# A change to a kernel

A Trainium2 kernel in raw Bass. Each change is traced through the code before it is run; then its result is given, and at the end why.

## The inputs

From the reference program:

~~~python
D_MODEL = 1024
BATCH = 1
SEQ = 512
DEPTH = 2
DEC_BATCH = 8
DEC_SEQ = 8
PAST_LEN = 2048
PAGE_SIZE = 128
MIX = D_MODEL
N_MIXERS = 4
GROUP_W = MIX // N_MIXERS
HEAD_DIM = 64
HEADS = GROUP_W // HEAD_DIM
CHUNK = 128
ROPE_BASE = 10000.0
FORGET_BIAS = 3.0
MOE_GROUPS = 4
EXPERTS_PER_GROUP = 4
N_EXPERTS = MOE_GROUPS * EXPERTS_PER_GROUP
TOP_K_IN_GROUP = 2
D_EXPERT = D_MODEL // 4
ALPHA = (2 * DEPTH) ** 0.25
BETA = (8 * DEPTH) ** -0.25
LN_EPS = 1e-5
RMS_EPS = 1e-6
COL_NAMES = ('a_u', 'a_v', 'b_q', 'b_k', 'b_v', 'b_g', 'c_q', 'c_k', 'c_v', 'c_o', 'c_i', 'c_f', 'd_q', 'd_k', 'd_v', 'd_f')
COL_WIDTHS = (GROUP_W,) * 10 + (HEADS, HEADS) + (GROUP_W,) * 3 + (HEADS,)
D_IN = sum(COL_WIDTHS)
VALUE_COLS = ('b_v', 'c_v', 'd_v')
kernel_name = 'hymba_style_hybrid_decoder_step'
~~~

The reference program's inputs, by name, type and shape:

~~~text
x_prompt: float32 [1, 512, 1024]
x_sample: float32 [8, 8, 1024]
cache_k: float32 [2, 160, 128, 4, 64]
cache_v: float32 [2, 160, 128, 4, 64]
cache_logf: float32 [2, 160, 128, 4]
page_table: int32 [8, 16]
state_ret: float32 [2, 8, 4, 64, 64]
state_mlstm_c: float32 [2, 8, 4, 64, 64]
state_mlstm_n: float32 [2, 8, 4, 64]
state_mlstm_m: float32 [2, 8, 4]
w_in: float32 [2, 1024, 3340]
b_in: float32 [2, 3340]
w_s: float32 [2, 4, 128, 128]
b_s: float32 [2, 4, 128]
g_mix: float32 [2, 1024]
w_out: float32 [2, 1024, 1024]
ln1_g: float32 [2, 1024]
ln1_b: float32 [2, 1024]
w_rg: float32 [2, 1024, 4]
b_rg: float32 [2, 4]
w_re: float32 [2, 4, 1024, 4]
b_re: float32 [2, 4, 4]
w1: float32 [2, 16, 1024, 256]
w3: float32 [2, 16, 1024, 256]
w2: float32 [2, 16, 256, 1024]
ln2_g: float32 [2, 1024]
ln2_b: float32 [2, 1024]
~~~

## The kernel

This version passes the check below. Parts that the changes do not touch are left out, as marked.

~~~python
import numpy as np
from contextlib import ExitStack
import concourse.bass as bass
from concourse import mybir
from concourse.alu_op_type import AluOpType as ALU
F32 = mybir.dt.float32
U32 = mybir.dt.uint32
I32 = mybir.dt.int32
ACT = mybir.ActivationFunctionType
AX = mybir.AxisListType
P = 128
D_MODEL = 1024
SEQ = 512
DEPTH = 2
DEC_BATCH = 8
DEC_SEQ = 8
PAST_LEN = 2048
PAGE_SIZE = 128
N_PAGES = PAST_LEN // PAGE_SIZE
N_POOL = (5 * DEC_BATCH * N_PAGES) // 4
HEADS = 4
HD = 64
GW = HEADS * HD
PAIRS = HEADS // 2
EXPERTS = 16
GROUPS = 4
D_EXPERT = D_MODEL // 4
ALPHA = (2 * DEPTH) ** 0.25
LN_EPS = 1e-5
RMS_EPS = 1e-6
SCALE = HD ** -0.5
KD = D_MODEL // P
NT = SEQ // P + 1
NP = NT - 1
NS = DEC_BATCH * DEC_SEQ
TOK = SEQ + NS
TOP_K = 2
BLOCK = P
MORE = TOP_K * TOK // (BLOCK + 1)
MORE_PER_EXPERT = -(-TOK // BLOCK) - 1
N_BLOCKS = EXPERTS + MORE
assert MORE % 2 == 0
KPP = PAST_LEN // P
RPP = PAGE_SIZE // KPP
BP = DEC_BATCH // 2
NEG = -1e30
RESET = -3e38
# ... lines 48 to 53 left out
D_IN = _at
SLAB = 512
N_SLABS = -(-D_IN // SLAB)
SLAB_ORDER = (0, 1, 5, 6, 2, 3, 4)
assert sorted(SLAB_ORDER) == list(range(N_SLABS))
UNITS = [(at, t) for t in range(NT) for at in range(2)] + [(at, t) for at in range(2, N_SLABS) for t in range(NT)]
UNIT_NO = {u: i for i, u in enumerate(UNITS)}
EARLY = 3
MERGED = ("a_u", "b_q", "c_q", "d_q")
PER_LAYER = {
# ... lines 64 to 81 left out
def make_tables():
# ... lines 83 to 91 left out
    def put(name, a):
        a = np.asarray(a, np.float64)
        a = a.reshape(a.shape[0], -1)
        full = np.zeros((P, a.shape[1]), f)
        full[:a.shape[0]] = a.astype(f)
        parts.append((name, full))
    put("ident", np.eye(P))
    put("sub_row", (i % RPP)[:, None])
    put("ones", np.ones((P, P)))
    put("upper", s <= t)
    put("after", s > t)
    put("neg_t", np.where(s <= t, 0.0, NEG))
# ... lines 104 to 137 left out
    put("c_dec_s", np.tile(np.exp(log_g * DEC_SEQ), (P, 1)))
# ... lines 139 to 145 left out
    put("rank", np.tile(np.arange(GROUPS, 0, -1), (P, 1)))
    put("before", s < t)
    e = np.arange(EXPERTS)
    put("first_row", np.tile(e * BLOCK, (P, 1)))
    put("more_row", np.tile(EXPERTS * BLOCK - BLOCK - e * BLOCK, (P, 1)))
    put("count", np.tile(np.arange(MORE), (P, 1)))
    put("experts", np.tile(e, (P, 1)))
# ... lines 153 to 157 left out
TABLE_COLS, TABLES = make_tables()
FIRST_TABLES = P + 1
class Due:
    def __init__(self):
        self.n = {}
    def __call__(self, sem, k=1):
        self.n[sem.name] = self.n.get(sem.name, 0) + k
        return self.n[sem.name]
def counted(layer):
    def upto(sem, n):
        return layer * PER_LAYER[sem.name] + n
    return upto
def b3(ap, n):
    return ap.unsqueeze(2).to_broadcast([ap.shape[0], ap.shape[1], n])
def rep(ap, n):
    return ap.unsqueeze(1).to_broadcast([ap.shape[0], n, ap.shape[1]])
def decoder(nc, d):
    ctx = ExitStack()
    with ctx:
        def sb(name, shape, dt=F32):
            return ctx.enter_context(nc.sbuf_tensor(name, shape, dt))
        moe_signals = []
        def sig(name):
            return ctx.enter_context(nc.semaphore(name))
        def moe_sig(name):
            moe_signals.append(sig(name))
            return moe_signals[-1]
        tab = sb("tab", [P, TABLES.shape[1]])
        def T(name, n=P):
            at, w = TABLE_COLS[name]
            return tab[0:n, at:at + w]
# ... lines 189 to 210 left out
        expert_rows = nc.dram_tensor("expert_rows", (N_BLOCKS * BLOCK, D_MODEL), F32, kind="Internal").ap()
        ps = ctx.enter_context(nc.psum_tensor("ps", [P, 8, SLAB], F32))
        zt = z[:, :].rearrange("p (t c) -> p t c", t=NT)
        xTv = xT[:, :].rearrange("p (k n) -> p k n", k=KD)
        def Z(t, name, n=P, w=GW):
            c = COLS[name]
            return zt[0:n, t, c:c + w]
        def Zall(name, w=GW):
            c = COLS[name]
            return zt[:, :, c:c + w]
        cut = [0]
        def stat(w):
            cut[0] += w
            assert cut[0] <= 600, cut[0]
            return small[:, cut[0] - w:cut[0]]
        def carve(tensor, start, *dims):
            n = int(np.prod(dims))
            v = tensor[:, start:start + n]
            if len(dims) == 2:
                v = v.rearrange("p (a b) -> p a b", b=dims[1])
            if len(dims) == 3:
                v = v.rearrange("p (a b c) -> p a b c", b=dims[1], c=dims[2])
            return v
# ... lines 234 to 260 left out
        NK = KPP + 1
        HQ = HEADS * DEC_SEQ
# ... lines 263 to 284 left out
        def rview(*dims):
            n = int(np.prod(dims))
            r_at[0] += n
            assert r_at[0] <= 2000
            return carve(moe_small, r_at[0] - n, *dims)
# ... lines 290 to 305 left out
        CACHE_STEPS = 8 * (DEC_BATCH + 1)
        B_STEPS, C_STEPS, D_STEPS = (1, 1, 1), (1, 1, 2, 1), (1, 1)
        MT, BC, NEW = 260, 388, 420
        CU = HEADS * (HD + 1)
        rows = [P] * NP + [NS]
        tiles = range(NT)
        s_tab = ctx.enter_context(nc.semaphore("tables_loaded"))
        s_rest = ctx.enter_context(nc.semaphore("more_tables_loaded"))
        s_slab = ctx.enter_context(nc.semaphore("first_slab_in"))
        s_x0 = ctx.enter_context(nc.semaphore("tokens_loaded"))
        s_fill = ctx.enter_context(nc.semaphore("expert_in_filled"))
        with nc.Block() as block:
            @block.sync
            def _(sp):
                sp.dma_start(tab[:, 0:FIRST_TABLES], d["tables"][:, 0:FIRST_TABLES]).then_inc(s_tab, 16)
                for i in range(N_PAGES):
                    sp.dma_start(pages[i * RPP:(i + 1) * RPP, :],
                                 d["page_table"][:, i:i + 1].rearrange("b o -> o b").to_broadcast([RPP, DEC_BATCH]),
                                 allow_slow_non_contiguous=True).then_inc(s_tab, 16)
                sp.dma_start(x[:, 0:NP, :], d["x_prompt"].rearrange("o (t p) n -> p (o t) n", p=P)).then_inc(s_x0, 16)
                sp.dma_start(x[0:NS, NP, :], d["x_sample"].rearrange("b s n -> (b s) n")).then_inc(s_x0, 16)
                sp.dma_start(slab[0][:, :, :], d["w_in"][0].rearrange("(k p) c -> p k c", p=P)[:, :, 0:SLAB]).then_inc(s_slab, 16)
                sp.dma_start(tab[:, FIRST_TABLES:], d["tables"][:, FIRST_TABLES:]).then_inc(s_rest, 16)
                sp.wait_ge(s_x0, 32)
            @block.vector
            def _(dve):
                dve.memset(zero[:, :], 0.0)
                dve.memset(x[NS:P, NP, :], 0.0)
                dve.memset(zt[NS:P, NP, :], 0.0)
                dve.wait_ge(s_tab, 16 * (1 + N_PAGES))
                dve.tensor_scalar(idx_f[:, :], pages[:, :], float(RPP), T("sub_row"), ALU.mult, ALU.add)
# ... lines 337 to 361 left out
        b_sc = sig("b_sc")
        b_sw = sig("b_sw")
# ... lines 364 to 477 left out
        k_in = [ctx.enter_context(nc.semaphore(f"k_gathered{i}")) for i in range(2)]
        v_in = ctx.enter_context(nc.semaphore("v_gathered"))
        l_in = ctx.enter_context(nc.semaphore("logf_gathered"))
        x_sent = ctx.enter_context(nc.semaphore("tokens_sent"))
        y_back = [ctx.enter_context(nc.semaphore(f"outputs_back{t}")) for t in range(NT)]
# ... lines 483 to 517 left out
        def v4(ap):
            return ap.rearrange("p t (h e) -> p t h e", h=HEADS)
        def th(ap, a=NT):
            return ap.rearrange("p (t h) -> p t h", t=a)
        def over_e(ap4, n=HD):
            return ap4.unsqueeze(3).to_broadcast([*ap4.shape, n])
        def heads(ap, w=HD):
            return ap.rearrange("p (h e) -> p h e", e=w)
        def by_par(ap):
            return ap.rearrange("p (b a) e -> p a b e", a=2)
# ... lines 528 to 530 left out
            def load_slab(of, at):
                g = SLAB_ORDER[at]
                w = min(SLAB, D_IN - g * SLAB)
                w_in_l = d["w_in"][of:of + 1].rearrange("o (k p) c -> p (o k) c", p=P)
                sp.dma_start(slab[at % 3][:, :, 0:w], w_in_l[:, :, g * SLAB:g * SLAB + w]).then_inc(w_slab[at % 3], 16)
            def load_bias(of):
                l = slice(of, of + 1)
                sp.dma_start(vbuf[:, 0:D_IN], d["b_in"][l, :].to_broadcast([P, D_IN])).then_inc(bias_in, 16)
                sp.dma_start(ws_nat, d["w_s"][l].rearrange("o h t s -> t (o h) s")).then_inc(ws_n, 16)
            def load_small(of):
                l = slice(of, of + 1)
                ws_l = d["w_s"][l].rearrange("o h t s -> t (o h) s")
                bs_l = d["b_s"][l].rearrange("o h t -> t (o h)")
                for b in range(DEC_BATCH):
                    at = slice(b * DEC_SEQ, (b + 1) * DEC_SEQ)
                    sp.dma_start(ws8[at], ws_l[0:DEC_SEQ, :, 0:DEC_SEQ]).then_inc(gate_in, 16)
                    sp.dma_start(bss[at, :], bs_l[0:DEC_SEQ, :], allow_slow_non_contiguous=True).then_inc(gate_in, 16)
                    sp.dma_start(mp_s[at, :], d["state_mlstm_m"][l, b, :].to_broadcast([DEC_SEQ, HEADS])).then_inc(gate_in, 16)
                sp.dma_start(bs[:, :], bs_l, allow_slow_non_contiguous=True).then_inc(gate_in, 16)
                sp.dma_start(gmix[:, :], d["g_mix"][l].rearrange("o (k p) -> p (o k)", p=P),
                             allow_slow_non_contiguous=True).then_inc(gate_in, 16)
# ... lines 552 to 599 left out
            def load_w13(e, s):
                sp.dma_start(w13[s][:, 0], d["w1"][e].rearrange("o (p k) f -> p (o k) f", p=P)).then_inc(w13_in[s], 16)
                sp.dma_start(w13[s][:, 1], d["w3"][e].rearrange("o (p k) f -> p (o k) f", p=P)).then_inc(w13_in[s], 16)
            def load_w2(e, s):
                sp.dma_start(w2[s], d["w2"][e].rearrange("o (p f) n -> p (o f) n", p=P)).then_inc(w2_in[s], 16)
            def expert_of(k):
                return bass.ds(layer * EXPERTS + sp.value_load(plan[0:1, bass.ds(k, 1)], min_val=0, max_val=EXPERTS - 1), 1)
# ... lines 607 to 656 left out
            def gather(to, table, b, sem):
                pool.indirect_dma_start(to, None, table, bass.IndirectOffsetOnAxis(idx_u[:, b:b + 1], 0)).then_inc(sem, 16)
            pool.wait_ge(idx_set, upto(idx_set, 2))
            def gather_keys(b, half):
                w = KPP * GW // 2
                pool.indirect_dma_start(kbuf[:, half * w:(half + 1) * w], None, ck,
                                        bass.IndirectOffsetOnAxis(idx_k[:, half, b:b + 1], 0)).then_inc(k_in[half], 16)
# ... lines 664 to 694 left out
        def scalar_layer(act, layer, due, own):
            L, upto = slice(layer, layer + 1), counted(layer)
            def link(ins):
                ins.then_inc(chain_a, 1)
                act.wait_ge(chain_a, own(chain_a))
            def f(out, in_, fn, **kw):
                return nc.scalar.activation(out, in_, fn, **kw)
            def root(out, in_, eps, scale, sem):
                f(out, in_, ACT.Sqrt, scale=scale, bias=eps).then_inc(sem, 1)
            def store(out, in_, **kw):
                act.dma_start(out, in_, **kw).then_inc(stored, 16)
                own(stored, 16)
            def take_turned(of, t):
                for i in (2 * t, 2 * t + 1):
                    act.wait_ge(xT_ps, counted(of)(xT_ps, i + 1))
                    f(xTv[:, 4 * (i % 2):4 * (i % 2) + 4, t * P:t * P + rows[t]], ps[:, 4 + i % 3, 0:4 * rows[t]].rearrange("p (k n) -> p k n", k=4),
                      ACT.Copy).then_inc(xT_sb, 1)
# ... lines 712 to 735 left out
            def copy_scores(j):
                act.wait_ge(e_row, upto(e_row, 8 * j + 8))
                if j >= 2:
                    act.wait_ge(e_s, upto(e_s, j - 1))
                f(srow[j % 2], ps[:, 1, :], ACT.Copy).then_inc(e_rsb, 1)
# ... lines 741 to 755 left out
            def cache_steps(n):
                for _ in range(n):
                    cache_step(next(steps))
            for t in tiles:
                n = rows[t]
                act.wait_ge(b_T, upto(b_T, t + 1))
                src = ps[:, 4, 0:4 * n].rearrange("p (a n) -> p a n", a=4)
                f(qkT[:, 0:2, 0:n], src[:, 0:2], ACT.Copy).then_inc(b_Tsb, 1)
                f(qkT[:, 2:4, 0:n], src[:, 2:4], ACT.Copy, scale=SCALE).then_inc(b_Tsb, 1)
                cache_steps(sum(B_STEPS) + (HEADS if t == NP else 0))
                if t == 1:
                    f(Zall("c_o"), Zall("c_o"), ACT.Sigmoid).then_inc(sigm_done, 1)
                if t == NP - 1:
                    act.wait_ge(b_state, upto(b_state, NP))
                    for par in range(2):
                        store(d["ret_prompt"][L].rearrange("o a (pr r) d e -> r d (o a pr) e", r=2)[par],
                              ret[par * HD:(par + 1) * HD])
            for t in tiles:
                n = rows[t]
                act.wait_ge(c_T, upto(c_T, t + 1))
                src = ps[:, 4, 0:4 * n].rearrange("p (a n) -> p a n", a=4)
                f(qkT[:, 0:2, 0:n], src[:, 0:2], ACT.Copy).then_inc(c_Tsb, 1)
                f(qkT[:, 2:4, 0:n], src[:, 2:4], ACT.Copy, scale=SCALE).then_inc(c_Tsb, 1)
                if t > 0:
                    act.wait_ge(c_up, upto(c_up, t))
                else:
                    act.wait_ge(c_free, upto(c_free, 1))
                f(vx[0:n, :, 0:HD], heads(Z(t, "c_v", n)), ACT.Copy).then_inc(c_vx, 1)
                cache_steps(C_STEPS[0])
                act.wait_ge(c_t, upto(c_t, t + 1))
                for h in range(HEADS):
                    c = t * HEADS + h
                    f(wexp[0:n, h, 0:n], wexp[0:n, h, 0:n], ACT.Exp, bias=gi[0:n, c:c + 1]).then_inc(c_w, 1)
                cache_steps(C_STEPS[1])
                act.wait_ge(c_mt, upto(c_mt, t + 1))
                f(we[0:n], wx[0:n], ACT.Exp).then_inc(c_exps, 1)
                act.wait_ge(c_gin, upto(c_gin, t + 1))
                f(ge[0:n], gx[0:n], ACT.Exp).then_inc(c_gs, 1)
                cache_steps(C_STEPS[2] + (C_STEPS[3] if t < NP else 1 + HEADS))
                if t == NP - 1:
                    act.wait_ge(c_cd, upto(c_cd, NP))
                    for par in range(2):
                        at = slice(par * HD, (par + 1) * HD)
                        store(d["mlstm_c_prompt"][L].rearrange("o a (pr r) d e -> r d (o a pr) e", r=2)[par],
                              mem[at, :, 0:HD])
                        store(d["mlstm_n_prompt"][L].rearrange("o a (pr r) d -> r d (o a pr)", r=2)[par],
                              mem[at, :, HD:HD + 1].rearrange("p a b -> p (a b)"), allow_slow_non_contiguous=True)
                    store(d["mlstm_m_prompt"][L].rearrange("o a h -> (o a) h"), mp_p[0:1, :])
            act.wait_ge(c_cd, upto(c_cd, NT))
            store(d["mlstm_m_sample"][L].rearrange("o b h -> (o b) h"), mp_s[0:NS:DEC_SEQ, :])
            cache_steps(1)
            for t in range(NP):
                act.wait_ge(d_T, upto(d_T, t + 1))
                src = ps[:, 4 + 2 * (t % 2), :].rearrange("p (a n) -> p a n", a=4)
                f(qTa[:, :, t * P:(t + 1) * P], src[:, 0:2], ACT.Copy, scale=SCALE).then_inc(d_Tsb, 1)
                f(kTa[:, :, t * P:(t + 1) * P], src[:, 2:4], ACT.Copy).then_inc(d_Tsb, 1)
                if t % 2:
                    cache_steps(1)
            cache_steps(1)
            act.wait_ge(rs_out, upto(rs_out, 16 * DEC_BATCH))
            for m in range(NP * HEADS + 1):
# ... lines 817 to 834 left out
            def layer_norm(t):
                n = rows[t]
                act.wait_ge(o_var, due(o_var))
                root(lnr[0:n, 0:1], lnmv[0:n, 1:2], T("ln_eps", n), 1.0, o_rstd)
# ... lines 839 to 857 left out
            def load_block(k, s):
                act.dma_start(xg[s], expert_rows[bass.ds(k * BLOCK, BLOCK), :]).then_inc(xg_in[s], 16)
            def turn_block(k2, s):
                for hf in range(2):
                    act.wait_ge(xgT_ps, k2 + (hf + 1))
                    f(xgT[s][:, 4 * hf:4 * hf + 4, :], ps[:, hf, :].rearrange("p (k n) -> p k n", k=4), ACT.Copy).then_inc(xgT_sb, 1)
            def act_gate(k, s, more, turn):
                if more:
                    load_block(k + 2, s)
                act.wait_ge(h_ps, k * 2 + 1)
                f(sil[s], ps[:, 2 + s, 0:2 * BLOCK], ACT.Silu).then_inc(sil_sb, 1)
                if turn:
                    turn_block(k * 2 + 2, 1 - s)
            def act_out(stored_, k, s):
                act.wait_ge(y_ps, k + 1)
                act.wait_ge(y_out[s], stored_)
                f(yo[s][:, SLAB:], ps[:, 5 + 2 * s, :], ACT.Copy).then_inc(y_sb, 1)
                act.wait_ge(y_sb, k * 2 + 5)
                act.dma_start(expert_rows[bass.ds(k * BLOCK, BLOCK), :], yo[s]).then_inc(y_out[s], 16)
# ... lines 877 to 908 left out
        def vector_layer(dve, layer, due, own):
            L, upto = slice(layer, layer + 1), counted(layer)
            V = nc.vector
            def link(ins, sem=None):
                sem = sem or chain_v
                ins.then_inc(sem, 1)
                dve.wait_ge(sem, own(sem))
            def tt(out, a, b, op):
                return V.tensor_tensor(out, a, b, op)
# ... lines 918 to 922 left out
            def key_terms():
                dve.wait_ge(e_cumps, upto(e_cumps, 1))
                link(V.tensor_copy(sfx[:, :, KPP - 1, :], ps[:, 5, 0:DEC_BATCH * HEADS].rearrange("p (b h) -> p b h", h=HEADS)), e_cumsb)
                for k in range(KPP - 2, -1, -1):
                    link(tt(sfx[:, :, k, :], sfx[:, :, k + 1, :], lfg[:, :, k + 1, :], ALU.add))
            def add_bias(of, i):
                at, t = UNITS[i]
                g, n = SLAB_ORDER[at], rows[t]
                w = min(SLAB, D_IN - g * SLAB)
                dve.wait_ge(z_ps, counted(of)(z_ps, i + 1))
                if t < NP:
                    tt(zt[0:n, t, g * SLAB:g * SLAB + w], ps[0:n, i % 4, 0:w], vbuf[0:n, g * SLAB:g * SLAB + w],
                       ALU.add).then_inc(z_sb, 1)
                else:
                    c, hw = g * SLAB, w // 2
                    tt(zt[0:NS, NP, c:c + hw], ps[0:NS, i % 4, 0:hw], vbuf[0:NS, c:c + hw], ALU.add)
                    tt(zt[0:NS, NP, c + hw:c + w], ps[NS:P, i % 4, 0:hw], vbuf[NS:P, c + hw:c + w], ALU.add).then_inc(z_sb, 1)
            for i, (at, t) in enumerate(UNITS):
# ... lines 941 to 983 left out
                if at == 3:
# ... lines 985 to 988 left out
                    dve.wait_ge(ws_ps, upto(ws_ps, 1))
                    tt(wsT[:, :, :], ps[:, 7, :].rearrange("p (h t) -> p h t", h=HEADS), rep(T("upper"), HEADS), ALU.mult).then_inc(ws_sb, 1)
                    dve.wait_ge(ws_ps, upto(ws_ps, 2))
                    V.tensor_copy(wsTs[:, :, :], ps[0:NS, 6, 0:GW].rearrange("p (h t) -> p h t", h=HEADS)).then_inc(ws_sb, 1)
# ... lines 993 to 1029 left out
            def sample_queries(name):
                link(V.tensor_copy(qd2[0:NS].rearrange("p h (r e) -> p h r e", r=2),
                                   heads(Z(NP, name, NS)).unsqueeze(2).to_broadcast([NS, HEADS, 2, HD])), qm_q)
                dve.wait_ge(qm_ps, due(qm_ps))
                for bp in range(BP):
                    m = tt(qm[:, bp], ps[:, 4, 0:GW].rearrange("p (h n) -> p h n", h=HEADS),
                           rep(T("seq_of")[:, bp * NS:(bp + 1) * NS], HEADS), ALU.mult)
                m.then_inc(qm_sb, 1)
            def sample_keys(w):
                for h in range(HEADS):
                    if h > 0:
                        dve.wait_ge(km_used, due(km_used))
                    tt(km[0:NS], rep(kd[0:NS, h * HD:(h + 1) * HD], DEC_BATCH), b3(T("in_seq", NS), HD), ALU.mult).then_inc(km_sb, 1)
                    cache_steps(1)
                due(km_used)
                dve.wait_ge(km_used, own(km_used, HEADS))
            def finish_sequence(i):
                dve.wait_ge(e_pv, upto(e_pv, i + 1))
                link(V.reciprocal(prec[:, 0:1], ps[:, 3, GW:GW + 1]))
                V.scalar_tensor_tensor(ym[:, i], ps[:, 3, 0:GW], prec[:, 0:1], T("own_head"), ALU.mult, ALU.mult).then_inc(e_ym, 1)
            def cache_step(u):
# ... lines 1051 to 1053 left out
                X = xs[i % 2]
                if g == 1:
# ... lines 1056 to 1059 left out
                    S = ps[:, 2, :].rearrange("p (k h t) -> p (k h) t", h=HEADS, t=DEC_SEQ)
# ... lines 1061 to 1078 left out
            def cache_steps(n):
                for _ in range(n):
                    cache_step(next(steps))
            for t in tiles:
                n, samp = rows[t], t == NP
                sfx_ = "_s" if samp else ""
                kdec = b3(T("k_dec" + sfx_, n), HD)
                link(tt(heads(kd[0:n]), heads(Z(t, "b_k", n)), kdec, ALU.mult), b_kd)
                cache_steps(B_STEPS[0])
                if samp:
                    sample_queries("b_q")
                dve.wait_ge(b_sc, upto(b_sc, t + 1))
# ... lines 1091 to 1094 left out
                yb = heads(Z(t, "b_q", n))
                if not samp:
                    link(tt(by_par(mix[0:n, :, 0:HD]), ps[0:n, 6:8, 0:2 * HD].rearrange("p a (b e) -> p a b e", b=2),
                            T("q_dec", n).rearrange("p (a b) -> p a b", a=2).unsqueeze(3).to_broadcast([n, 2, 2, HD]), ALU.mult))
                else:
                    link(tt(mix[0:n, :, 0:HD], heads(ps[0:n, 6, 0:GW]), b3(T("q_dec_s", n), HD), ALU.mult))
                link(tt(yb, heads(ps[0:n, 4, 0:GW]), mix[0:n, :, 0:HD], ALU.add))
                if not samp:
                    link(tt(ret[:, :, :], ret[:, :, :], b3(T("c_dec"), HD), ALU.mult))
                    dve.wait_ge(b_up, upto(b_up, t + 1))
                    for par in range(2):
                        at = slice(par * HD, (par + 1) * HD)
                        m = tt(ret[at], ret[at], ps[at, 5, 0:4 * HD].rearrange("p (a b) -> p a b", a=2)[:, :, par * HD:(par + 1) * HD], ALU.add)
                    link(m, b_state)
                else:
                    sample_keys("b")
                    link(tt(rs, rs, T("c_dec_s").unsqueeze(1).unsqueeze(3).to_broadcast([P, BP, HEADS, HD]), ALU.mult))
                    link(tt(rs.rearrange("p (x a) h e -> p x (a h e)", x=2), rs.rearrange("p (x a) h e -> p x (a h e)", x=2), ps[:, 4:6, :], ALU.add), b_state)
                cache_steps(B_STEPS[2])
            V.memset(vx[:, :, HD:HD + 1], 1.0).then_inc(c_free, 1)
            dve.wait_ge(c_free, upto(c_free, 1))
            for t in tiles:
                n, samp = rows[t], t == NP
                sfx_ = "_s" if samp else ""
                mp = mp_s if samp else mp_p
                g_t, b_t = [a[0:n, t * HEADS:(t + 1) * HEADS] for a in (gi, cum)]
                link(V.scalar_tensor_tensor(gp[0:n], mp[0:n], T("start" + sfx_, n), g_t, ALU.add, ALU.max))
                tt(diag[0:n, :, 0:n], rep(T("ident", n)[:, 0:n], HEADS), b3(gp[0:n], n), ALU.mult).then_inc(c_dg, 1)
                cache_steps(C_STEPS[0])
                if samp:
                    sample_queries("c_q")
                dve.wait_ge(c_row, upto(c_row, t + 1))
                mr = mrow_flat[0:n, 0:HEADS * n]
                link(V.tensor_tensor_scan(mr, T("reset" + sfx_, n), ps[0:n, 5, 0:HEADS * n], 0.0, ALU.add, ALU.max))
                mr = mr.rearrange("p (h n) -> p h n", h=HEADS)
                tt(wexp[0:n, :, 0:n], rep(T("neg_ts" if samp else "neg_t", n), HEADS), mr, ALU.subtract).then_inc(c_t, 1)
                link(tt(diag[0:n, :, 0:n], rep(T("ident", n)[:, 0:n], HEADS), mr, ALU.mult))
                link(V.tensor_reduce(mcol[0:n], diag[0:n, :, 0:n], AX.X, ALU.add))
                tt(wx[0:n, 0:HEADS], mp[0:n], mcol[0:n], ALU.subtract)
                V.tensor_copy(mtb[0:n, HEADS:], b_t)
                link(tt(mtb[0:n, 0:HEADS], b_t, mcol[0:n], ALU.add))
                link(V.tensor_scalar(wx[0:n, HEADS:], mtb[0:n, 0:HEADS], -1.0, None, ALU.mult), c_mt)
                cache_steps(C_STEPS[1])
                dve.wait_ge(c_last, upto(c_last, t + 1))
                link(V.tensor_copy(lastv[0:n], ps[0:n, 5, 0:2 * HEADS]))
                link(tt(lastv[0:n, HEADS:], lastv[0:n, HEADS:], lastv[0:n, 0:HEADS], ALU.subtract))
                tt(gx[0:n, 0:HEADS], g_t, lastv[0:n, HEADS:], ALU.add)
                link(tt(gx[0:n, HEADS:], mp[0:n], lastv[0:n, HEADS:], ALU.add), c_gin)
                V.tensor_copy(mp[0:n], lastv[0:n, 0:HEADS])
                dve.wait_ge(c_gs, upto(c_gs, t + 1))
                link(V.scalar_tensor_tensor(heads(kd[0:n]), heads(Z(t, "c_k", n)), SCALE, b3(ge[0:n, 0:HEADS], HD), ALU.mult, ALU.mult), c_kd)
                dve.wait_ge(c_sc, upto(c_sc, t + 1))
                dve.wait_ge(c_w, upto(c_w, HEADS * (t + 1)))
                tt(sw[0:n, :, 0:n].rearrange("p (a b) n -> p a b n", a=2), ps[0:n, 6:8, 0:2 * n].rearrange("p a (b n) -> p a b n", b=2),
                   by_par(wexp[0:n, :, 0:n]), ALU.mult).then_inc(c_sw, 1)
                cache_steps(C_STEPS[2])
                dve.wait_ge(c_out, upto(c_out, t + 1))
                dve.wait_ge(c_exps, upto(c_exps, t + 1))
                wst = b3(we[0:n, 0:HEADS], HD + 1)
                if not samp:
                    link(tt(by_par(mix[0:n]), ps[0:n, 6:8, 0:2 * (HD + 1)].rearrange("p a (b e) -> p a b e", b=2), by_par(wst), ALU.mult))
                else:
                    link(tt(mix[0:n], heads(ps[0:n, 6, 0:HEADS * (HD + 1)], HD + 1), wst, ALU.mult))
                link(tt(mix[0:n], heads(ps[0:n, 4, 0:HEADS * (HD + 1)], HD + 1), mix[0:n], ALU.add))
                dcol = mix[0:n, :, HD:HD + 1].rearrange("p h o -> p (h o)")
                link(V.scalar_tensor_tensor(den[0:n], dcol, -1.0, we[0:n, HEADS:], ALU.mult, ALU.max))
                link(tt(den[0:n], den[0:n], dcol, ALU.max))
                link(V.reciprocal(rden[0:n], den[0:n]))
                link(tt(heads(Z(t, "c_q", n)), mix[0:n, :, 0:HD], b3(rden[0:n], HD), ALU.mult))
                if not samp:
                    for par in range(2):
                        at = slice(par * HD, (par + 1) * HD)
# ... lines 1167 to 1174 left out
                else:
# ... lines 1176 to 1182 left out
                    link(m, c_cd)
                cache_steps(C_STEPS[3] if t < NP else 1)
            cache_steps(1)
            cache_steps(2)
# ... lines 1187 to 1197 left out
            def d_finish(c):
                dve.wait_ge(d_o, upto(d_o, HEADS * (c + 1)))
                dve.wait_ge(d_exp, upto(d_exp, HEADS * (c + 1)))
                at = slice(c * HEADS, (c + 1) * HEADS)
                link(V.reciprocal(drec[:, at], rsum[:, at]))
                tt(heads(Z(c, "d_q")), heads(ps[:, 7, 0:GW]), b3(drec[:, at], HD), ALU.mult).then_inc(d_y, 1)
# ... lines 1204 to 1229 left out
            def head_norm(a):
                y = v4(Zall(MERGED[a]))
                link(tt(y, y, over_e(th(n_sum[:, a * NT * HEADS:(a + 1) * NT * HEADS])), ALU.mult))
# ... lines 1233 to 1254 left out
            def layer_norm(t, gcol_, src):
                n = rows[t]
                X = src[0:n, t, :]
# ... lines 1258 to 1284 left out
            NR = GROUPS + EXPERTS
            tt(rt[:, 0:NP, :], ps[:, 7, 0:NP * NR].rearrange("p (t c) -> p t c", t=NP), rep(br, NP), ALU.add)
            link(tt(rt[0:NS, NP, :], ps[0:NS, 7, NP * NR:NT * NR], br[0:NS], ALU.add))
            def first_max(v, vmax, hot):
                link(V.tensor_reduce(vmax, v, AX.X, ALU.max))
                link(tt(hot, v, over(vmax), ALU.is_equal))
                link(tt(hot, hot, rank, ALU.mult))
                link(V.tensor_reduce(r_m, hot, AX.X, ALU.max))
                link(tt(hot, hot, over(r_m), ALU.is_equal))
            def over(v):
                return b3(v, 4)
# ... lines 1296 to 1351 left out
            def dve_gate(k, s):
                dve.wait_ge(sil_sb, k + 1)
                tt(sil[s], sil[s], ps[:, 2 + s, 2 * BLOCK:], ALU.mult).then_inc(hT_sb, 1)
            def dve_turn(k, s):
                dve.wait_ge(h_ps, k * 2 + 2)
                V.tensor_copy(hT[s].rearrange("p a n -> p (a n)"), ps[:, 2 + s, 0:2 * BLOCK]).then_inc(hT_sb, 1)
            def dve_out(k, i, s):
                dve.wait_ge(y_ps, k + 1)
                dve.wait_ge((y_out0, y_out1)[s], i * 16 + 16)
                V.tensor_copy(yo[s][:, 0:SLAB], ps[:, 4 + 2 * s, :]).then_inc(y_sb, 1)
# ... lines 1362 to 1376 left out
            def combine(t):
                n = rows[t]
                dve.wait_ge(y_init, upto(y_init, t + 1))
                dve.wait_ge(y_back[t], upto(y_back[t], 16 * TOP_K))
                link(V.scalar_tensor_tensor(x[0:n, t, :], yg[0:n, t, 0, :], r_w1[0:n, t:t + 1], x[0:n, t, :], ALU.mult, ALU.add))
                link(V.scalar_tensor_tensor(x[0:n, t, :], yg[0:n, t, 1, :], r_w2[0:n, t:t + 1], x[0:n, t, :], ALU.mult, ALU.add,
                                            accum_out=n_st[0:n, t, 0:1]))
                link(V.tensor_scalar(n_st[0:n, t, 1:2], n_st[0:n, t, 0:1], -1.0 / D_MODEL, None, ALU.mult), n_mean)
                V.scalar_tensor_tensor(yg[0:n, t, 0, :], x[0:n, t, :], n_st[0:n, t, 1:2], kbuf[0:n, 2 * D_MODEL:3 * D_MODEL], ALU.add, ALU.mult)
            def rescale(t):
                n = rows[t]
                dve.wait_ge(n_std, upto(n_std, t + 1))
                link(V.reciprocal(n_st[0:n, t, 3:4], n_st[0:n, t, 3:4]))
                V.scalar_tensor_tensor(x[0:n, t, :], yg[0:n, t, 0, :], n_st[0:n, t, 3:4], kbuf[0:n, 3 * D_MODEL:4 * D_MODEL], ALU.mult, ALU.add).then_inc(n_done, 1)
# ... lines 1391 to 1398 left out
        def tensor_layer(pe, layer, due):
            L, upto = slice(layer, layer + 1), counted(layer)
            mm = nc.tensor.matmul
            tr = nc.tensor.transpose
            idn = T("ident")
            def turn_x(t, base):
                n = rows[t]
                for hf in range(2):
                    i = 2 * t + hf
                    if i >= 3:
                        pe.wait_ge(xT_sb, upto(xT_sb, base + i - 2))
                    for k in range(4):
                        c = (4 * hf + k) * P
                        m = tr(ps[:, 4 + i % 3, k * n:(k + 1) * n], x[0:n, t, c:c + P], idn[0:n, 0:n])
                    m.then_inc(xT_ps, 1)
            if layer == 0:
# ... lines 1415 to 1420 left out
            def turn_qk(t, q, k, bank, sem):
                n = rows[t]
                for a, name in enumerate((q, q, k, k)):
                    c = COLS[name] + a % 2 * P
                    m = tr(ps[:, bank, a * n:(a + 1) * n], zt[0:n, t, c:c + P], idn[0:n, 0:n])
                m.then_inc(sem, 1)
            def forget_sums():
                pe.wait_ge(gate_sb, upto(gate_sb, 1))
                for t in tiles:
                    n = rows[t]
                    lfd = lambda c: th(lf)[0:n, c, HEADS:]
                    for c in range(t if t < NP else 0):
                        mm(ps[0:n, 7, 2 * P + t * HEADS:2 * P + (t + 1) * HEADS], T("ones"), lfd(c), start=(c == 0), stop=False)
                    m = mm(ps[0:n, 7, 2 * P + t * HEADS:2 * P + (t + 1) * HEADS], T("upper" if t < NP else "upper_s", n), lfd(t), start=(t in (0, NP)), stop=True)
                m.then_inc(d_cum, 1)
                turn_qk(NP, "d_q", "d_k", 4, e_T)
            def later_gates():
                pe.wait_ge(e_tot, upto(e_tot, 1))
                mm(ps[:, 5, 0:DEC_BATCH * HEADS], T("after"), sufp, start=True, stop=True).then_inc(e_cumps, 1)
            for i, (at, t) in enumerate(UNITS):
                n, g = rows[t], SLAB_ORDER[at]
                w = min(SLAB, D_IN - g * SLAB)
                if at == 3 and t == 0:
                    pe.wait_ge(ws_n, upto(ws_n, 16))
                    for h in range(HEADS):
                        m = tr(ps[:, 7, h * P:(h + 1) * P], ws_nat[:, h, :], idn)
                    m.then_inc(ws_ps, 1)
                    pe.wait_ge(ws_s8, upto(ws_s8, 1))
                    for h in range(HEADS):
                        m = tr(ps[0:NS, 6, h * NS:(h + 1) * NS], ws_exp[0:NS, h, :], idn[0:NS, 0:NS])
                    m.then_inc(ws_ps, 1)
                if at == 5 and t == 0:
                    pe.wait_ge(ws_sb, upto(ws_sb, 2))
                    pe.wait_ge(f_gates, upto(f_gates, 1))
                    for t_ in tiles:
                        n_ = rows[t_]
                        m = mm(ps[0:n_, 7, t_ * HEADS:(t_ + 1) * HEADS], T("upper" if t_ < NP else "upper_s", n_), th(lf)[0:n_, t_, 0:HEADS], start=True, stop=True)
                    m.then_inc(gate_ps, 1)
                    pe.wait_ge(va_ready, upto(va_ready, 1))
# ... lines 1460 to 1490 left out
            def scores(t, sem):
                n = rows[t]
                for pair in range(PAIRS):
                    for par in range(2):
                        at = slice(par * HD, (par + 1) * HD)
                        m = mm(ps[0:n, 6 + par, pair * n:(pair + 1) * n], qkT[at, 2 + pair, 0:n], qkT[at, pair, 0:n], start=True, stop=True)
                m.then_inc(sem, 1)
            def sample_queries():
                pe.wait_ge(qm_q, due(qm_q))
                for h in range(HEADS):
                    m = tr(ps[:, 4, h * NS:(h + 1) * NS], qd2[0:NS, h, :], idn[0:NS, 0:NS])
                m.then_inc(qm_ps, 1)
            def mixed(t, state, sstate, w, val, sem):
                n = rows[t]
                if t == NP:
                    pe.wait_ge(qm_sb, due(qm_sb))
                    pe.wait_ge(s_in, upto(s_in, 16 * 3 * DEC_BATCH))
                for h in range(HEADS):
                    m = mm(ps[0:n, 4, h * w:(h + 1) * w], sw[0:n, h % 2 * 2 + h // 2, 0:n], val(h), start=True, stop=True)
                if t < NP:
                    for pair in range(PAIRS):
                        for par in range(2):
                            at = slice(par * HD, (par + 1) * HD)
                            m = mm(ps[0:n, 6 + par, pair * w:(pair + 1) * w], qkT[at, pair, 0:n], state[at, pair, :], start=True, stop=True)
                else:
                    for h in range(HEADS):
                        for bp in range(BP):
                            m = mm(ps[0:n, 6, h * w:(h + 1) * w], qm[:, bp, h, :], sstate[:, bp, h, :], start=(bp == 0), stop=(bp == BP - 1))
                m.then_inc(sem, 1)
            def sample_update(w, val, place):
                for h in range(HEADS):
                    pe.wait_ge(km_sb, due(km_sb))
                    for bp in range(BP):
                        m = mm(place(bp, h), km[0:NS, 2 * bp:2 * bp + 2, :].rearrange("p a b -> p (a b)"), val(h), start=True, stop=True)
                    m.then_inc(km_used, 1)
                    cache_steps(1)
            pe.wait_ge(rope_done, upto(rope_done, 1))
            pe.wait_ge(gate_sb, upto(gate_sb, 1))
            pe.wait_ge(e_Tsb, upto(e_Tsb, 1 + 2 * PAIRS))
            pe.wait_ge(e_cumsb, upto(e_cumsb, 1))
            kv = kbuf[:, :].rearrange("p (k c) -> p k c", k=KPP)
            vv = vbuf[:, :].rearrange("p (k c) -> p k c", k=KPP)
            def cache_scores(u):
                r, pair, j = u // 2 % 4, u % 2, u // 8
                pe.wait_ge(e_ksb, upto(e_ksb, u + 1))
                if u % 8 == 0 and j >= 1:
                    pe.wait_ge(e_rsb, upto(e_rsb, j))
                for a in range(4):
                    m = mm(ps[a * HQ:(a + 1) * HQ, 1, r * P:(r + 1) * P], qz[:, pair, j, :], kTs[u % 2][:, a * P:(a + 1) * P],
                           start=(pair == 0), stop=(pair == 1))
                m.then_inc(e_row, 1)
            def turn_scores(j):
                pe.wait_ge(e_rsb, upto(e_rsb, j + 1))
                if j > 0:
                    pe.wait_ge(e_pm, upto(e_pm, j))
                for r in range(4):
                    m = tr(ps[:, 2, r * P:(r + 1) * P], srow[j % 2][:, r * P:(r + 1) * P], idn)
                m.then_inc(e_s, 1)
            def cache_values(j):
                pe.wait_ge(v_in, upto(v_in, 16 * (j + 1)))
                pe.wait_ge(e_p, upto(e_p, j + 1))
                for k in range(KPP):
                    a = k % 4
                    mm(ps[a * HQ:(a + 1) * HQ, 3, 0:GW], pp[j % 2][:, k, :], vv[:, k, :], start=(k < 4), stop=(k >= KPP - 4 and a > 0))
                c = COLS["d_v"]
                mm(ps[0:HQ, 3, 0:GW], pp[j % 2][0:NS, KPP, :], zt[0:NS, NP, c:c + GW], start=False, stop=True)
                pe.wait_ge(e_lf, upto(e_lf, j + 1))
                for a in range(4):
                    m = mm(ps[a * HQ:(a + 1) * HQ, 3, GW:GW + 1], ptot, T("ones")[:, 0:1], start=True, stop=True)
                m.then_inc(e_pv, 1)
            def cache_step(u):
                i, g = u // 8, u % 8
                j = i - 1
                if i < DEC_BATCH:
# ... lines 1565 to 1568 left out
                    for a in range(4):
                        m = tr(ps[:, 0, a * P:(a + 1) * P], kv[:, g // 2 * 4 + a, g % 2 * P:(g % 2 + 1) * P], idn)
                    m.then_inc(e_kps, 1)
                if u >= 1 and u <= 8 * DEC_BATCH:
# ... lines 1573 to 1575 left out
                        pe.wait_ge(e_xs, upto(e_xs, j))
                    c = NEW + j % 2 * HQ
                    for pair in range(PAIRS):
                        m = mm(ps[0:NS, 3, c:c + HQ], kTn[:, pair, :], qz[:, pair, j, :], start=(pair == 0), stop=(pair == 1))
                    m.then_inc(e_psum, 1)
                if j >= 0 and g == 1:
                    turn_scores(j)
                if j >= 0 and g == 2:
                    pe.wait_ge(e_pm, upto(e_pm, j + 1))
                    if j >= 1:
                        pe.wait_ge(e_ym, upto(e_ym, j))
                    tr(ps[0:HQ, 3, MT:MT + P], pmax, idn).then_inc(e_mt, 1)
                if j >= 0 and g == 4:
                    pe.wait_ge(e_dg, upto(e_dg, j + 1))
                    mm(ps[:, 3, BC:BC + HQ], T("ones", HQ), pdiag[0:HQ], start=True, stop=True).then_inc(e_bc, 1)
                if g == 7 and j >= 0:
                    cache_values(j)
            steps = iter(range(CACHE_STEPS))
            def cache_steps(n):
                for _ in range(n):
                    cache_step(next(steps))
            for t in tiles:
                n = rows[t]
                if t > 0:
                    pe.wait_ge(b_state, upto(b_state, t))
                turn_qk(t, "b_q", "b_k", 4, b_T)
                cache_steps(B_STEPS[0])
                pe.wait_ge(b_Tsb, upto(b_Tsb, 2 * t + 2))
                scores(t, b_sc)
                if t == NP:
                    sample_queries()
                val = lambda h: zt[0:n, t, COLS["b_v"] + h * HD:COLS["b_v"] + (h + 1) * HD]
                cache_steps(B_STEPS[1])
                pe.wait_ge(b_sw, upto(b_sw, t + 1))
                mixed(t, ret, rs, HD, val, b_out)
                pe.wait_ge(b_kd, upto(b_kd, t + 1))
                if t < NP:
                    for pair in range(PAIRS):
                        c = COLS["b_v"] + pair * P
                        m = mm(ps[:, 5, pair * P:(pair + 1) * P], kd[:, pair * P:(pair + 1) * P], zt[:, t, c:c + P], start=True, stop=True)
                    m.then_inc(b_up, 1)
                else:
                    sample_update(HD, val, lambda bp, h: ps[:, 4 + bp // 2, (bp % 2 * HEADS + h) * HD:(bp % 2 * HEADS + h + 1) * HD])
                cache_steps(B_STEPS[2])
            pe.wait_ge(b_state, upto(b_state, NT))
            for t in tiles:
                n = rows[t]
                W = HD + 1
                if t > 0:
                    pe.wait_ge(c_cd, upto(c_cd, t))
                turn_qk(t, "c_q", "c_k", 4, c_T)
                pe.wait_ge(c_dg, upto(c_dg, t + 1))
                m = mm(ps[0:n, 5, 0:HEADS * n], T("ones", n)[:, 0:n], diag[0:n, :, 0:n], start=True, stop=True)
                m.then_inc(c_row, 1)
                cache_steps(C_STEPS[0])
                pe.wait_ge(c_Tsb, upto(c_Tsb, 2 * t + 2))
                scores(t, c_sc)
                if t == NP:
                    sample_queries()
                cache_steps(C_STEPS[1])
                pe.wait_ge(c_mt, upto(c_mt, t + 1))
                mm(ps[0:n, 5, 0:2 * HEADS], T("last" if t < NP else "last_s", n), mtb[0:n, :], start=True, stop=True).then_inc(c_last, 1)
                cache_steps(C_STEPS[2])
                val = lambda h: vx[0:n, h, :]
                pe.wait_ge(c_sw, upto(c_sw, t + 1))
                pe.wait_ge(c_vx, upto(c_vx, t + 1))
                mixed(t, mem, cs, W, val, c_out)
                pe.wait_ge(c_kd, upto(c_kd, t + 1))
                if t < NP:
                    for pair in range(PAIRS):
                        m = mm(ps[:, 5, pair * 2 * W:(pair + 1) * 2 * W], kd[:, pair * P:(pair + 1) * P],
                               vx[:, 2 * pair:2 * pair + 2, :].rearrange("p a b -> p (a b)"), start=True, stop=True)
                    m.then_inc(c_up, 1)
                else:
                    sample_update(W, val, lambda bp, h: ps[:, 4 + bp, h * W:(h + 1) * W])
                    for bp in range(BP):
                        m = mm(ps[:, 7, CU + bp * HEADS:CU + (bp + 1) * HEADS], T("last_of", NS)[:, bp * P:(bp + 1) * P], ge[0:NS, HEADS:], start=True, stop=True)
                    m.then_inc(c_up, 1)
                cache_steps(C_STEPS[3] if t < NP else 1)
            cache_steps(1)
            pe.wait_ge(c_cd, upto(c_cd, NT))
            for t in range(NP):
                if t >= 2:
                    pe.wait_ge(d_Tsb, upto(d_Tsb, 2 * t - 2))
                turn_qk(t, "d_q", "d_k", 4 + 2 * (t % 2), d_T)
                if t % 2:
                    cache_steps(1)
            for h in range(HEADS):
                pe.wait_ge(d_dg, upto(d_dg, h + 1))
                if h >= 2:
                    pe.wait_ge(d_ncr, upto(d_ncr, h - 1))
                mm(ps[:, 5 + 2 * (h % 2), :], T("ones"), dg[h % 2].rearrange("p a b -> p (a b)"), start=True, stop=True).then_inc(d_row, 1)
            pe.wait_ge(d_Tsb, upto(d_Tsb, 2 * NP))
            def logits(m_):
                c, h = m_ // HEADS, m_ % HEADS
                w = (c + 1) * P
                at = slice(h % 2 * HD, (h % 2 + 1) * HD)
                if m_ >= 2:
                    pe.wait_ge(d_lgx, upto(d_lgx, m_ - 1))
                mm(ps[:, 4 + 2 * (m_ % 2), 0:w], qTa[at, h // 2, c * P:(c + 1) * P], kTa[at, h // 2, 0:w], start=True, stop=False)
                mm(ps[:, 4 + 2 * (m_ % 2), c * P:w], idn, T("neg_q"), start=False, stop=True).then_inc(d_lg, 1)
            def values(m_):
                c, h = m_ // HEADS, m_ % HEADS
                pe.wait_ge(d_pTsb, upto(d_pTsb, m_ + 1))
                if c >= 1 and h == 0:
                    pe.wait_ge(d_y, upto(d_y, c))
                v = COLS["d_v"] + h * HD
                for s in range(c + 1):
                    m = mm(ps[:, 7, h * HD:(h + 1) * HD], pT[m_ % 2][:, s, :], zt[:, s, v:v + HD], start=(s == 0), stop=(s == c))
                m.then_inc(d_o, 1)
            pe.wait_ge(d_ncr, upto(d_ncr, HEADS))
            cache_steps(1)
            for m_ in range(NP * HEADS + 2):
                if m_ < NP * HEADS:
                    logits(m_)
                if m_ >= 2:
                    values(m_ - 2)
                if 1 <= m_ <= NP * HEADS:
                    pe.wait_ge(d_exp, upto(d_exp, m_))
                    for s in range((m_ - 1) // HEADS + 1):
                        m = tr(ps[:, 5, s * P:(s + 1) * P], lg[(m_ - 1) % 2][:, s * P:(s + 1) * P], idn)
                    m.then_inc(d_pT, 1)
                if m_ < NP * HEADS:
                    cache_steps(D_STEPS[m_ % 2])
            for u in steps:
                cache_step(u)
            pe.wait_ge(e_ym, upto(e_ym, DEC_BATCH))
            for i in range(DEC_BATCH):
                c = NS - DEC_SEQ - DEC_SEQ * i
                m = mm(ps[0:NS, 0, 0:GW], T("to_row")[:, c:c + NS], ym[:, i], start=(i == 0), stop=(i == DEC_BATCH - 1))
            m.then_inc(e_fin, 1)
            for i in range(2 * NT):
                t, hf = i % NT, i // NT
                n = rows[t]
                if t == 0:
                    pe.wait_ge(merged, upto(merged, hf + 1))
                if i >= 4:
                    pe.wait_ge(m_sb, upto(m_sb, i - 3))
                for k in range(4):
                    kk = 4 * hf + k
                    c = COLS[MERGED[kk // 2]] + kk % 2 * P
                    m = tr(ps[:, 4 + i % 4, k * n:(k + 1) * n], zt[0:n, t, c:c + P], idn[0:n, 0:n])
                m.then_inc(m_ps, 1)
            pe.wait_ge(m_sb, upto(m_sb, 2 * NT))
            pe.wait_ge(wout_in, upto(wout_in, 32))
            NR = GROUPS + EXPERTS
            def router(t):
                n = rows[t]
                pe.wait_ge(xT_sb, upto(xT_sb, 2 * (NT + t + 1)))
                for k in range(KD):
                    m = mm(ps[0:n, 7, t * NR:(t + 1) * NR], xTv[:, k, t * P:t * P + n], wr[:, k, :], start=(k == 0), stop=(k == KD - 1))
                m.then_inc(r_ps, 1)
# ... lines 1728 to 1753 left out
            W = NP * EXPERTS
# ... lines 1755 to 1760 left out
            def pe_turn(i, s):
                pe.wait_ge((xg_in0, xg_in1)[s], i * 16 + 16)
                for hf in range(2):
                    for k in range(4):
                        m = tr(ps[:, hf, k * P:(k + 1) * P], xg[s][:, 4 * hf + k::KD], idn)
                    m.then_inc(xgT_ps, 1)
            def pe_h(i, k, s):
                pe.wait_ge((w13_in0, w13_in1)[s], i * 32 + 32)
                pe.wait_ge(xgT_sb, k * 2 + 2)
                for q in range(KD):
                    m = mm(ps[:, 2 + s, :].rearrange("p (w f) -> p w f", w=2), xgT[s][:, q, :], w13[s][:, :, q, :], start=(q == 0), stop=(q == KD - 1))
                m.then_inc(h_ps, 1)
            def pe_turn_h(k, s):
                pe.wait_ge(hT_sb, k * 2 + 1)
                for c in range(2):
                    m = tr(ps[:, 2 + s, c * BLOCK:(c + 1) * BLOCK], sil[s][:, c::2], idn)
                m.then_inc(h_ps, 1)
            def pe_y(i, k, s):
                pe.wait_ge((w2_in0, w2_in1)[s], i * 16 + 16)
                pe.wait_ge(hT_sb, k * 2 + 2)
                pe.wait_ge(y_sb, k * 2 + 3)
                for hf in range(2):
                    for c in range(2):
                        m = mm(ps[:, 4 + 2 * s + hf, :], hT[s][:, c, :], w2[s][:, c, hf * SLAB:(hf + 1) * SLAB], start=(c == 0), stop=(c == 1))
                m.then_inc(y_ps, 1)
# ... lines 1786 to 1806 left out
            def _(sp):
                for layer in range(DEPTH):
                    sync_layer(sp, layer)
            @block.gpsimd
            def _(pool):
                for layer in range(DEPTH):
                    gpsimd_layer(pool, layer)
            @block.scalar
            def _(act):
                due, own = Due(), Due()
                for layer in range(DEPTH):
                    scalar_layer(act, layer, due, own)
            @block.vector
            def _(dve):
                due, own = Due(), Due()
                for layer in range(DEPTH):
                    vector_layer(dve, layer, due, own)
            @block.tensor
            def _(pe):
                due = Due()
                for layer in range(DEPTH):
                    tensor_layer(pe, layer, due)
_INS = ["x_prompt", "x_sample", "cache_k", "cache_v", "cache_logf", "page_table", "state_ret", "state_mlstm_c",
        "state_mlstm_n", "state_mlstm_m", "w_in", "b_in", "w_s", "b_s", "g_mix", "w_out", "ln1_g", "ln1_b",
        "w_rg", "b_rg", "w_re", "b_re", "w1", "w3", "w2", "ln2_g", "ln2_b"]
_KV = (HEADS, HD)
_OUTS = [("y_prompt", (1, SEQ, D_MODEL)), ("y_sample", (DEC_BATCH, DEC_SEQ, D_MODEL)),
# ... lines 1834 to 1841 left out
def kernel(**inputs):
# ... lines 1843 to 1846 left out
    for name in _INS + ["tables"]:
# ... lines 1848 to 1851 left out
        d[name] = nc.dram_tensor("in_" + name, a.shape, mybir.dt.from_np(a.dtype), kind="ExternalInput").ap()
    for name, shape in _OUTS:
        d[name] = nc.dram_tensor("out_" + name, shape, F32, kind="ExternalOutput").ap()
# ... lines 1855 to 1858 left out
~~~

## The check

Each version is built for the chip and then run in the instruction-level simulator with its race detector on. The run must end, and the outputs must be finite and agree with the reference within bounds. A version can fail by a data race, a semaphore race, a deadlock, NaN or inf, wrong values, a read of memory that it has not written, or a refusal by the build. The simulator fills memory that was never written with NaN and refuses most reads of bytes that still belong to an earlier tile.

## Change 1, to the kernel above

~~~diff
--- before.py
+++ after.py
@@ -1524,6 +1524,9 @@
                         m = mm(place(bp, h), km[0:NS, 2 * bp:2 * bp + 2, :].rearrange("p a b -> p (a b)"), val(h), start=True, stop=True)
                     m.then_inc(km_used, 1)
                     cache_steps(1)
+            def keep_warm(n):
+                for _ in range(n):
+                    mm(ps[:, 7, 3 * P:4 * P], idn, T("upper"), start=True, stop=True)
             pe.wait_ge(rope_done, upto(rope_done, 1))
             pe.wait_ge(gate_sb, upto(gate_sb, 1))
             pe.wait_ge(e_Tsb, upto(e_Tsb, 1 + 2 * PAIRS))
@@ -1600,12 +1603,14 @@
                     pe.wait_ge(b_state, upto(b_state, t))
                 turn_qk(t, "b_q", "b_k", 4, b_T)
                 cache_steps(B_STEPS[0])
+                keep_warm(2)
                 pe.wait_ge(b_Tsb, upto(b_Tsb, 2 * t + 2))
                 scores(t, b_sc)
                 if t == NP:
                     sample_queries()
                 val = lambda h: zt[0:n, t, COLS["b_v"] + h * HD:COLS["b_v"] + (h + 1) * HD]
                 cache_steps(B_STEPS[1])
+                keep_warm(2)
                 pe.wait_ge(b_sw, upto(b_sw, t + 1))
                 mixed(t, ret, rs, HD, val, b_out)
                 pe.wait_ge(b_kd, upto(b_kd, t + 1))
@@ -1624,19 +1629,23 @@
                 if t > 0:
                     pe.wait_ge(c_cd, upto(c_cd, t))
                 turn_qk(t, "c_q", "c_k", 4, c_T)
+                keep_warm(2)
                 pe.wait_ge(c_dg, upto(c_dg, t + 1))
                 m = mm(ps[0:n, 5, 0:HEADS * n], T("ones", n)[:, 0:n], diag[0:n, :, 0:n], start=True, stop=True)
                 m.then_inc(c_row, 1)
                 cache_steps(C_STEPS[0])
+                keep_warm(2)
                 pe.wait_ge(c_Tsb, upto(c_Tsb, 2 * t + 2))
                 scores(t, c_sc)
                 if t == NP:
                     sample_queries()
                 cache_steps(C_STEPS[1])
+                keep_warm(2)
                 pe.wait_ge(c_mt, upto(c_mt, t + 1))
                 mm(ps[0:n, 5, 0:2 * HEADS], T("last" if t < NP else "last_s", n), mtb[0:n, :], start=True, stop=True).then_inc(c_last, 1)
                 cache_steps(C_STEPS[2])
                 val = lambda h: vx[0:n, h, :]
+                keep_warm(2)
                 pe.wait_ge(c_sw, upto(c_sw, t + 1))
                 pe.wait_ge(c_vx, upto(c_vx, t + 1))
                 mixed(t, mem, cs, W, val, c_out)
@@ -1676,6 +1685,7 @@
                 mm(ps[:, 4 + 2 * (m_ % 2), c * P:w], idn, T("neg_q"), start=False, stop=True).then_inc(d_lg, 1)
             def values(m_):
                 c, h = m_ // HEADS, m_ % HEADS
+                keep_warm(2)
                 pe.wait_ge(d_pTsb, upto(d_pTsb, m_ + 1))
                 if c >= 1 and h == 0:
                     pe.wait_ge(d_y, upto(d_y, c))
@@ -1691,6 +1701,7 @@
                 if m_ >= 2:
                     values(m_ - 2)
                 if 1 <= m_ <= NP * HEADS:
+                    keep_warm(2)
                     pe.wait_ge(d_exp, upto(d_exp, m_))
                     for s in range((m_ - 1) // HEADS + 1):
                         m = tr(ps[:, 5, s * P:(s + 1) * P], lg[(m_ - 1) % 2][:, s * P:(s + 1) * P], idn)
~~~

### Trace

1. Hunks in order.
 - Hunk 1 defines `keep_warm(n)`: n fp32 matmuls into `ps[:, 7, 3 * P:4 * P]`, that is bank 7, 128 partitions, columns 384..511, operands `idn` and `T("upper")`, `start=True`, no wait, no increment.
 - Hunk 2 (b loop): two matmuls before the `b_Tsb` wait and two before the `b_sw` wait.
 - Hunk 3 (c loop): two before each of `c_dg`, `c_Tsb`, `c_mt` and `c_sw`.
 - Hunk 4: two at the head of `values`, before `d_pTsb` and `d_y`.
 - Hunk 5: two before `d_exp`.

2. Operands. `idn` is 128x128 and `T("upper")` is 128x128, both in `tab`, so the output is 128x128 fp32, 512 bytes per partition inside one 2 KiB bank. It is legal. Are the table bytes written first? `forget_sums` and the gate matmuls already read `T("upper")` on this queue earlier in the layer. No new name is undefined.

3. Do columns 384..511 of bank 7 hold live data? In the b and c loops `scores` uses `pair * n` with n = 128: columns 0..255. `mixed` for c reaches 2*65 = 130. The c sample update in bank 7 (bp = 3) reaches 260, and `CU` adds 16 columns up to 276. `forget_sums` uses 256..275. `values` uses 0..255. `d_row` for odd h fills all 512 columns, but it lies after the c loop, and `pe.wait_ge(d_ncr, upto(d_ncr, HEADS))` stands before the first d-loop `keep_warm`. No data column is overwritten.

4. Does `start=True` clear bits that an open group needs? The Trainium skill's PSUM page says the clear covers the whole bank on the written quadrants. In `values`, `keep_warm(2)` comes before s = 0, which itself starts its group, and the s loop runs with nothing between. For m_ = 0 there is one matmul; for m_ = 15 (c = 3) four run together. The b and c groups in bank 7 are single matmuls. Accumulation survives.

5. Semaphores. The new matmuls neither increment nor wait, so all counts keep their values and no cycle is added. No semaphore race or deadlock comes from this diff.

6. Who else uses bank 7 while a new matmul runs? Take the c loop, t = 0. PE does `scores(t, c_sc)`, writing banks 6 and 7, then waits `c_mt`, issues the c_last matmul, runs `cache_steps(C_STEPS[2])`, then `keep_warm(2)`, and only afterwards `pe.wait_ge(c_sw, upto(c_sw, t + 1))`. VectorE, after `c_sc` and `c_w`, reads `ps[0:n, 6:8, 0:2 * n]` and then increments `c_sw`. So the VectorE read of bank 7 in all quadrants precedes `c_sw`, while the PE write of bank 7 is before that wait. Does anything order them? The cache step between has its own waits, its lines partly left out, but the printed part waits on nothing tied to this read. At t = 2 the picture is identical; at t = 4, n = 64 and `2 * n` = 128 columns, quadrants 0 and 1.

7. The d loop has no cache step in between. At m_ = 5, `values(3)` ends with `d_o` = 4; next PE runs `keep_warm(2)` and waits `d_exp`. VectorE's `d_finish(0)` waits `d_o` >= 4 and reads `ps[:, 7, 0:GW]`, incrementing `d_y` afterwards. PE meets the `d_y` wait only in `values(4)`, after two `keep_warm` calls. Before the change PE wrote bank 7 there only behind `pe.wait_ge(d_y, upto(d_y, c))`; the new writes stand in front of it. For the last group, c = 3, `values(15)` is the final PE step of the loop, so no `keep_warm` follows.

8. The bytes differ: 384..511 against 0..255. Is that enough? The Trainium skill's PSUM page says a TensorE write and a VectorE read of one bank and quadrant collide even at disjoint columns, and that guards must be by bank and quadrant. The check counts a PSUM bank conflict as a data race. The b-loop score read is left out at 1091-1094, so it is not used here.

9. Weighing. Values, accumulation bits, operands and counts all close. What remains is the unordered use of bank 7 by PE and VectorE, at `c_sw` and in `d_finish`. It is reached in the first layer. A detector that compares only bytes would let the disjoint columns through, which keeps a pass well possible. The forecast is a data race of the bank-conflict kind.

Verdict before the run: it fails with a data race (chance of passing: 41 in 100).

### Result

The version failed with a data race.

~~~text
PsumBankConflict: PSUM bank conflict (core 0): DVE READ(ps) and the earlier PE WRITE(ps) both use PSUM bank 7, partitions 0-31, and nothing orders them: the earlier instruction is PE instruction #449 and engine DVE is only synchronized with PE instructions through #439.
Prior Instruction I-5775 :  PE Matmult out=[dt.float32@ps_set+3968:[[4096, 128], [1, 128]]] in=[dt.float32@tab_set+257:[[4375, 128], [1, 128]], dt.float32@tab_set:[[4375, 128], [1, 128]]] start_tensor_calc=True stop_tensor_calc=True tile_size=(128, 128) tile_position=(0, 0) 
Current Instruction I-2755 : DVE TensorTensor wait:S[b_sc]>=1 out=[dt.float32@ring_set+9216:[[12288, 128], [1, 512]]] in=[dt.float32@ps_set+3072:[[4096, 128], [512, 2], [1, 256]], dt.float32@tab_set+897:[[4375, 128], [1, 512]]] op=AluOpType.mult  update:S[b_sw]++1
~~~

## Trying a fix

The message shows the b loop, which step 8 set aside: at `b_sc` >= 1, DVE reads banks 6 and 7 (offset 3072, two 512-column banks). The PE write at 3968 is bank 7, column 384: the second b-loop `keep_warm`, PE #449, whereas `b_sc` orders DVE only through #439. PE's `b_sw` wait comes later. Steps 6 and 7 found the same slip before `c_sw` and around `d_finish`. Each site needs a bank without an open reader. Before `b_sw`, bank 4 is free after `b_Tsb`; at NP `sample_queries` occupies it, but bank 5 is free. Before `c_sw`, `c_mt` frees bank 4; before `d_exp`, `d_pTsb` or `d_ncr` frees bank 5. In `values`, bank 7 needs `d_y` first. Other sites stay safe; before `c_mt`, the later `c_last` orders DVE's read.

~~~diff
--- before.py
+++ after.py
@@ -1525,7 +1525,7 @@
                     m.then_inc(km_used, 1)
                     cache_steps(1)
-            def keep_warm(n):
+            def keep_warm(n, bank=7):
                 for _ in range(n):
-                    mm(ps[:, 7, 3 * P:4 * P], idn, T("upper"), start=True, stop=True)
+                    mm(ps[:, bank, 3 * P:4 * P], idn, T("upper"), start=True, stop=True)
             pe.wait_ge(rope_done, upto(rope_done, 1))
             pe.wait_ge(gate_sb, upto(gate_sb, 1))
@@ -1611,5 +1611,5 @@
                 val = lambda h: zt[0:n, t, COLS["b_v"] + h * HD:COLS["b_v"] + (h + 1) * HD]
                 cache_steps(B_STEPS[1])
-                keep_warm(2)
+                keep_warm(2, 4 if t < NP else 5)
                 pe.wait_ge(b_sw, upto(b_sw, t + 1))
                 mixed(t, ret, rs, HD, val, b_out)
@@ -1646,5 +1646,5 @@
                 cache_steps(C_STEPS[2])
                 val = lambda h: vx[0:n, h, :]
-                keep_warm(2)
+                keep_warm(2, 4)
                 pe.wait_ge(c_sw, upto(c_sw, t + 1))
                 pe.wait_ge(c_vx, upto(c_vx, t + 1))
@@ -1686,8 +1686,8 @@
             def values(m_):
                 c, h = m_ // HEADS, m_ % HEADS
+                if c >= 1 and h == 0:
+                    pe.wait_ge(d_y, upto(d_y, c))
                 keep_warm(2)
                 pe.wait_ge(d_pTsb, upto(d_pTsb, m_ + 1))
-                if c >= 1 and h == 0:
-                    pe.wait_ge(d_y, upto(d_y, c))
                 v = COLS["d_v"] + h * HD
                 for s in range(c + 1):
@@ -1702,5 +1702,5 @@
                     values(m_ - 2)
                 if 1 <= m_ <= NP * HEADS:
-                    keep_warm(2)
+                    keep_warm(2, 5)
                     pe.wait_ge(d_exp, upto(d_exp, m_))
                     for s in range((m_ - 1) // HEADS + 1):
~~~

A pass is expected. Every moved matmul follows the waits that retire its bank's earlier readers, and later readers wait for PE signals issued after it. Columns 384 to 511 hold no data still to be read, and no accumulation group is open. Exchanging the `d_y` and `d_pTsb` waits adds no cycle, since no signal stood between them. The remaining risk is an unprinted reader of bank 5 or 7, likely small because the original writes rely on the same waits. Chance of passing: 88 in 100.

The patched version passed the check.

The run confirms that the conflict is gone with all `keep_warm` calls kept; the patched version was not run on a chip. The patch cures the fault, though no hunk was tested alone. It gives up filler during the `d_y` wait at a group's start. "`c_mt` frees bank 4" is half: `c_Tsb` retires ScalarE's read, `c_mt` VectorE's at NP. The bank 5 readers behind `d_pTsb` and `d_ncr` are left out and were inferred.

## Why change 1 failed

The deciding rule, on the Trainium skill's PSUM page, is that a TensorE write and a VectorE read conflict by bank and partition quadrant, so disjoint columns are no protection.

Before the change, PE's next write to the banks under read stood behind the wait for their reader: `b_sw` and `c_sw` before `mixed`, `d_y` before a new group in `values`. The filler matmuls stood in front of those waits.

The PSUM page says that such a meeting raises `PSUM_COLLISION` and mostly gives the reader wrong data. A run of the failing version on the chip would go wrong whenever the two overlap in time (not run).

The trace in hindsight. The forecast of a data race of the bank-conflict kind was right, against a 41 in 100 chance of passing. The rule in step 8 and the order of PE's calls in step 7 hold. The trace put the fault at `c_sw` and `d_finish`, while the run stopped earlier, at the b-loop read, which step 8 set aside as left out. The printed `b_sc` increment and `b_sw` wait on PE, with the `b_sc` wait that VectorE shows, already pointed to the same order.

Step 6 has two slips: it speaks of one cache step where `C_STEPS[2]` is 2, and it calls `t = 2` identical although the steps there are 31 and 32, and step 31 runs `cache_values` with its `e_p` and `e_lf` waits. It also passes over the steps at `t = 4`, which are 41 and 42: step 42 waits for the `e_pm` of sequence 4, and VectorE takes its own step 41 only after its read, so that tile may already have been ordered; the line that raises `e_pm` is left out. Its point on cache steps also rests partly on left-out lines.

The result settles the doubt in step 9: the checker does not compare bytes only. The c and d conflicts were not shown by a run, since the failing version stopped before them; they are inferred by the same reasoning, and where VectorE calls `d_finish` is left out. The patched version moves or re-banks the calls there and passes.

To carry over. When filler matmuls are added to a PE queue, check their PSUM bank and quadrants, not only their columns, against every VectorE or ScalarE access that no semaphore orders with them; the PE wait that protects such an access may stand several waits later, as `d_y` does.
